# A change to a kernel

A Trainium2 kernel in raw Bass. Each change is traced through the code before it is run; then its result is given, and at the end why.

## The inputs

From the reference program:

~~~python
D_MODEL = 1024
BATCH = 1
SEQ = 2048
DEPTH = 1
CHUNK = 64
NORM_EPS = 1e-6
POOL_WIDTH = D_MODEL // 4
POOL_WINDOWS = (2, 4, 8, 16)
POOL_GROUPS = len(POOL_WINDOWS)
POOL_GROUP_DIM = POOL_WIDTH // POOL_GROUPS
ATTN_HEAD_DIM = 64
ATTN_HEADS = D_MODEL // 256
ATTN_V_DIM = 2 * ATTN_HEAD_DIM
ATTN_QK_WIDTH = ATTN_HEADS * 2 * ATTN_HEAD_DIM
ATTN_V_WIDTH = ATTN_HEADS * ATTN_V_DIM
ROPE_THETA = 10000.0
Q_BLOCK = 128
SSM_WIDTH = D_MODEL // 4
SSM_GROUP_DIM = 16
SSM_GROUPS = SSM_WIDTH // SSM_GROUP_DIM
SSM_STATE = 64
DT_MIN = 0.001
DT_MAX = 0.1
IN_WIDTH = POOL_WIDTH + 2 * ATTN_QK_WIDTH + ATTN_V_WIDTH + SSM_WIDTH
N_BRANCHES = 3
MOE_GROUPS = 4
EXPERTS_PER_GROUP = 8
N_EXPERTS = MOE_GROUPS * EXPERTS_PER_GROUP
TOP_K_EXPERT = 2
EXPERT_FF = 512
MOE_BLOCK = 128
kernel_name = "hybrid_chunk_causal_pool_diffattn_s5_hmoe"
~~~

The reference program's inputs, by name, type and shape:

~~~text
x: float32 [1, 2048, 1024]
c: float32 [1, 1024]
positions: int32 [1, 2048]
ada_w: float32 [1, 1024, 6144]
ada_b: float32 [1, 6144]
norm1_g: float32 [1, 1024]
w_in: float32 [1, 1024, 2048]
pool_w: float32 [1, 4, 64, 64]
pool_scale: float32 [1, 256]
q_norm_g: float32 [1, 64]
k_norm_g: float32 [1, 64]
lambda_q1: float32 [1, 64]
lambda_k1: float32 [1, 64]
lambda_q2: float32 [1, 64]
lambda_k2: float32 [1, 64]
subln_g: float32 [1, 128]
lam_re: float32 [1, 16, 64]
lam_im: float32 [1, 16, 64]
log_dt: float32 [1, 16]
b_re: float32 [1, 16, 64, 16]
b_im: float32 [1, 16, 64, 16]
c_re: float32 [1, 16, 16, 64]
c_im: float32 [1, 16, 16, 64]
d_skip: float32 [1, 256]
glu_w: float32 [1, 256, 256]
glu_b: float32 [1, 256]
proj_a: float32 [1, 256, 1024]
proj_b: float32 [1, 512, 1024]
proj_c: float32 [1, 256, 1024]
gate_w: float32 [1, 1024, 3072]
gate_b: float32 [1, 3072]
w_out: float32 [1, 1024, 1024]
norm2_g: float32 [1, 1024]
router_g_w: float32 [1, 1024, 4]
router_g_b: float32 [1, 4]
router_e_w: float32 [1, 1024, 32]
router_e_b: float32 [1, 32]
moe_w1: float32 [1, 32, 1024, 512]
moe_w3: float32 [1, 32, 1024, 512]
moe_w2: float32 [1, 32, 512, 1024]
~~~

## The kernel

This version passes the check below. Parts that the changes do not touch are left out, as marked.

~~~python
import math
from contextlib import ExitStack
import numpy as np
import concourse.bass as bass
from concourse import mybir
F32 = mybir.dt.float32
F32R = mybir.dt.float32r
I32 = mybir.dt.int32
U32 = mybir.dt.uint32
ALU = mybir.AluOpType
ACT = mybir.ActivationFunctionType
AX = mybir.AxisListType.X
P = 128
T = 2048
D = 1024
KD = D // P
NT = T // P
TB = T // 512
# ... lines 19 to 31 left out
GROUPS = 16
SL = 8
SC = T // SL
# ... lines 35 to 70 left out
class Chain:
    def __init__(self, eng, sem):
        self.eng, self.sem, self.n = eng, sem, 0
    def __call__(self, ins):
        self.n += 1
        ins.then_inc(self.sem, 1)
        self.eng.wait_ge(self.sem, self.n)
KEPT = []
class Stage:
    def __init__(self, nc, name):
        self.nc, self.name, self.ctx, self.sems = nc, name, ExitStack(), []
# ... lines 82 to 85 left out
    def sb(self, name, shape, dt=F32):
        return self.ctx.enter_context(self.nc.sbuf_tensor(f"{self.name}_{name}", shape, dt))
    def ps(self, name, shape):
        return self.ctx.enter_context(self.nc.psum_tensor(f"{self.name}_{name}", shape, F32))
    def sem(self, name):
        s = self.ctx.enter_context(self.nc.semaphore(f"{self.name}_{name}"))
        self.sems.append(s)
        return s
# ... lines 94 to 97 left out
    def end(self):
        for s in self.sems:
            self.nc.sync.sem_clear(s)
        self.nc.all_engine_barrier()
def const(g, name):
    a, b = CONSTS[name]
    return g["consts"][:, a:b]
# ... lines 105 to 120 left out
    first, last = KD, 2 * KD
    slots, placed, owed = [], first, 0
# ... lines 123 to 137 left out
def stage_attention(nc, g, h_hi, h_lo, late_hi, late_lo, wt):
    RING = 3
# ... lines 140 to 153 left out
    with Stage(nc, "att") as s:
# ... lines 155 to 158 left out
        S = s.sb("S", [P, RING, 2, T])
# ... lines 160 to 165 left out
        gb, gcol, lq = g["gate_bias"], g["att_gcol"], g["att_lq"]
# ... lines 167 to 173 left out
        bank = [s.ps(f"bank{i}", [P, 512]) for i in range(8)]
# ... lines 175 to 178 left out
        gate_stored = [s.sem("gate_stored0"), s.sem("gate_stored1")]
        qk_ready = [s.sem(f"qk_ready{i}") for i in range(TB)]
        with nc.Block() as block:
# ... lines 182 to 335 left out
            def _(act):
# ... lines 337 to 376 left out
                for h in range(HEADS):
# ... lines 378 to 416 left out
                    for c in range(4):
                        act.wait_ge(q["o_turned"], 4 * h + c + 1)
                        nc.scalar.activation(S[:, (NT * h + NT - 1) % RING, 0, c * 512:(c + 1) * 512].bitcast(F32R), bank[c][:], ACT.Copy,
                                             scale=gcol[:, 0:1]).then_inc(q["o_placed"], 1)
# ... lines 421 to 425 left out
            def _(dve):
# ... lines 427 to 466 left out
                def lower(c):
                    dve.wait_ge(q["w_high"], c)
                    nc.vector.tensor_tensor(w_lo[c % 2][:].rearrange("p k n -> p (k n)"), raw[:].rearrange("p k n -> p (k n)"),
                                            w_hi[c % 2][:].rearrange("p k n -> p (k n)").bitcast(F32), ALU.subtract).then_inc(q["w_split"], 1)
# ... lines 471 to 523 left out
        s.end()
def cols(nc, sp, to, row, n, sem):
    sp.dma_start(to, row.rearrange("a (k p) -> p (a k)", p=P), allow_slow_non_contiguous=True).then_inc(sem, 16)
def gate_tiles(sb, ctx, wt, gate_bias):
# ... lines 528 to 548 stand in the diff
        sp.dma_start(self.tiles["raw"][:], src[:, :, bass.ds((self.c0 + j) * P, P)]).then_inc(self.raw_ready, 16)
    def load_next(self, sp, j):
        if self.last and j + 2 >= self.count:
            return
        sp.wait_ge(self.w_split, j + 1)
        self.load(sp, j + 2)
    def store(self, sp, u):
        if u % 2 == 0:
            self.load_next(sp, u // 2)
        sp.wait_ge(self.placed, u + 1)
        at = slice(T // 2 + u % 2 * 512, T // 2 + u % 2 * 512 + 512)
        sp.dma_start(self.g["gateT"][bass.ds(self.c0 + u // 2, 1), :, at].rearrange("a p n -> p (a n)"),
                     self.tiles["out"][:, u % 2, :]).then_inc(self.stored[u % 2], 16)
    def wait_all(self, sp):
# ... lines 563 to 570 stand in the diff
        if j >= 1:
            act.wait_ge(self.raw_ready, 16 * j)
        b = (self.ring + j + 1) % 3
        if j >= 2:
            act.wait_ge(self.summed, 2 * (j - 1))
        self.nc.scalar.copy(self.tiles["w_hi"][b][:].rearrange("p k n -> p (k n)"),
                            self.tiles["raw"][:].rearrange("p k n -> p (k n)")).then_inc(self.w_high, 1)
    def lower(self, pool, j):
        pool.wait_ge(self.w_high, j + 1)
        b = (self.ring + j + 1) % 3
        self.nc.gpsimd.tensor_tensor(self.tiles["w_lo"][b][:].rearrange("p k n -> p (k n)"), self.tiles["raw"][:].rearrange("p k n -> p (k n)"),
# ... lines 582 to 593 stand in the diff
        u, k = n // KD, n % KD
        j, high, low = u // 2, self.h_hi[u % 2], self.h_lo[u % 2]
        b = (self.ring + j) % 3
        if k == 0 and u % 2 == 0 and j >= 1:
            pe.wait_ge(self.w_split, j)
        if k == 0 and u >= 2:
            pe.wait_ge(self.placed, u - 1)
        pe.matmul(self.bank[u % 2][:], self.tiles["w_hi"][b][:, k, :], high[:, k, :], start=k == 0, stop=False)
        pe.matmul(self.bank[u % 2][:], self.tiles["w_hi"][b][:, k, :], low[:, k, :], start=False, stop=False)
        mm = pe.matmul(self.bank[u % 2][:], self.tiles["w_lo"][b][:, k, :], high[:, k, :], start=False, stop=k == KD - 1)
        if k == KD - 1:
            mm.then_inc(self.summed, 1)
def stage_pool(nc, g, uc, tiles, h_hi, h_lo):
    with Stage(nc, "pooling") as s:
# ... lines 608 to 614 left out
        bank = [s.ps(f"bank{i}", [P, 512]) for i in range(6)]
        u_ready = [s.sem("u_ready0"), s.sem("u_ready1")]
        small, zeroed, c_ready = s.sem("small"), s.sem("zeroed"), s.sem("c_ready")
        dve_done, pooled, mixed, placed = s.sem("dve_done"), s.sem("pooled"), s.sem("mixed"), s.sem("placed")
        y_high, y_split, y_stored = s.sem("y_high"), s.sem("y_split"), s.sem("y_stored")
        h_ready = s.sem("h_ready")
        fill = GateFill(nc, g, s, tiles, h_hi, h_lo, 0, 3, 0)
        with nc.Block() as block:
            @block.sync
            def _(sp):
# ... lines 625 to 637 left out
                for c in range(2):
# ... lines 639 to 642 left out
                    sp.dma_start(g["y_hi"][:, c, :], ya_hi[:, c, :].bitcast(F32)).then_inc(y_stored, 16)
                    sp.dma_start(g["y_lo"][:, c, :], ya_lo[:, c, :].bitcast(F32)).then_inc(y_stored, 16)
                sp.wait_ge(c_ready, 32)
                fill.wait_all(sp)
                sp.wait_ge(y_stored, 64)
# ... lines 648 to 654 stand in the diff
            def _(pe):
                for n in range(8):
                    c, tb = n // TB, n % TB
# ... lines 658 to 670 left out
            def _(act):
                fill.higher(act, 0)
                for n in range(8):
                    c, tb = n // TB, n % TB
                    if tb == 0:
                        for u in range(3 * c, 3 * c + 3):
                            fill.out(act, u)
                    if n == 0:
                        act.wait_ge(small, 16 * 5)
                    act.wait_ge(mixed, n + 1)
                    at = slice(tb * 512, (tb + 1) * 512)
                    nc.scalar.activation(ya[:, c, at], bank[n % 2][:], ACT.Copy, scale=ps_col[:, c:c + 1]).then_inc(placed, 1)
                    act.wait_ge(placed, n + 1)
                    nc.scalar.copy(ya_hi[:, c, at], ya[:, c, at]).then_inc(y_high, 1)
# ... lines 685 to 714 left out
def stage_ssm(nc, g, uc, ycT, tiles, h_hi, h_lo):
    GU = 4
    LEVELS = (SC - 1).bit_length()
    with Stage(nc, "ssm") as s:
        UY = s.sb("UY", [P, 2, GROUPS, SL * 16])
        B1, B2 = s.sb("B1", [P, GROUPS, 16]), s.sb("B2", [P, GROUPS, 16])
        C1, C2 = s.sb("C1", [P, GROUPS, 16]), s.sb("C2", [P, GROUPS, 16])
# ... lines 722 to 732 left out
        dcol = s.sb("dcol", [P, 2, 2])
        glu = s.sb("glu", [P, 2, 256])
        E = s.sb("E", [P, GU, 2 * SL, 16])
        Et = s.sb("Et", [P, GU, SL, 16])
        M2 = s.sb("M2", [P, GU, SL, 16])
        c1 = s.sb("c1", [P, GU, 16])
        M1 = s.sb("M1", [P, GU, P])
        TT = s.sb("TT", [P, GU, P])
        X = s.sb("X", [P, GU, SC + 1])
        RJ, R, ucp, U = (ycT[:].rearrange("p a n -> p (a n)")[:, i * 1024:(i + 1) * 1024] for i in range(4))
        RJ = RJ.rearrange("p (a b n) -> p a b n", a=2, b=GU)
        R = R.rearrange("p (a b n) -> p a b n", a=2, b=GU)
        ucp = ucp.rearrange("p (a b n) -> p a b n", a=2, b=GU)
        U = U.rearrange("p (b n) -> p b n", b=GU)
        apt = s.sb("apt", [P, 2, LEVELS, GU])
        ycp = s.sb("ycp", [P, 2, 4, P])
        bank = [s.ps(f"bank{i}", [P, 512]) for i in range(6)]
        names = ("small dve_done act_done exped exped2 wrapped sined turned placed c_turned ready "
                 "e_ready u_copied u_turned u_placed m_turned m_placed k_summed k_placed v_summed v_placed "
                 "rj_ready r_ready stepped scanned y_summed y_placed m2_ready y_turned skipped squared "
                 "gated gelued glued opened y_high y_split").split()
# ... lines 754 to 760 stand in the diff
                for j, n in enumerate(("lam_re", "lam_im")):
                    for r in range(2):
                        sp.dma_start(lam[:, j, r * 64:(r + 1) * 64], g[n][0]).then_inc(q["small"], 16)
                sp.dma_start(dt[:], g["log_dt"].broadcast_to([P, GROUPS])).then_inc(q["small"], 16)
# ... lines 765 to 767 left out
                for m, names_ in enumerate((("c_re", "c_im"), ("c_im", "c_re"))):
                    for r in range(2):
                        sp.dma_start(craw[:, m, :, r * 64:(r + 1) * 64],
                                     g[names_[r]][0].rearrange("(h g) c p -> (g c) h p", h=2)).then_inc(q["small"], 16)
                cols(nc, sp, dcol[:, 0, :], g["d_skip"], 2, q["small"])
# ... lines 773 to 785 stand in the diff
                for hc in range(2):
                    for f in range(2):
                        for j0 in range(0, SL, 4):
                            if n >= 4:
                                pe.wait_ge(q["placed"], n - 3)
                            v = uc[:, hc, f * 1024:(f + 1) * 1024].rearrange("p (n j) -> p j n", j=SL)
# ... lines 792 to 798 stand in the diff
                    mm = pe.transpose(bank[4][:, j * 16:(j + 1) * 16], lam[:, j, :], const(g, "ident")[0:16, 0:16])
                mm.then_inc(q["c_turned"], 1)
                for m in range(2):
# ... lines 802 to 809 stand in the diff
                for hc in range(2):
                    for f in range(2):
                        for j0 in range(0, SL, 4):
                            act.wait_ge(q["turned"], n + 1)
                            for j in range(4):
                                ins = nc.scalar.copy(UY[:, f, hc * 8:(hc + 1) * 8, (j0 + j) * 16:(j0 + j + 1) * 16],
# ... lines 816 to 824 stand in the diff
                nc.scalar.activation(t[2][:], t[0][:], ACT.Exp).then_inc(q["exped"], 1)
                act.wait_ge(q["wrapped"], 1)
# ... lines 827 to 833 stand in the diff
                tt, ts = nc.vector.tensor_tensor, nc.vector.tensor_scalar
                link(nc.vector.memset(half_pi[:], math.pi / 2))
                link(nc.vector.memset(E[:], 0.0))
                link(nc.vector.memset(X[:], 0.0))
# ... lines 838 to 887 left out
                link(tt(C2[:], q2[:], ki, ALU.mult))
                link(tt(B1[:], B1[:], C2[:], ALU.add))
                link(tt(B2[:], q2[:], kr, ALU.mult))
                link(tt(C2[:], q1[:], ki, ALU.mult))
                link(tt(B2[:], B2[:], C2[:], ALU.subtract))
# ... lines 893 to 917 stand in the diff
                        def bb(b):
                            return b[:, mine, :].unsqueeze(2).broadcast_to([P, GU, SL, 16])
# ... lines 920 to 1064 stand in the diff
                        return a[:, hc, f * 1024:(f + 1) * 1024].rearrange("p (n i) -> p i n", i=SL)[:, i0:i0 + 4, :]
                    nc.vector.scalar_tensor_tensor(tokens(ycT), tokens(uc), dcol[:, 0, hc:hc + 1],
                                                   bank[n % 4][:].rearrange("p (i n) -> p i n", i=4), ALU.mult, ALU.add).then_inc(q["skipped"], 1)
                dve.wait_ge(q["skipped"], 8)
# ... lines 1069 to 1074 left out
                    nc.vector.tensor_tensor(b, b, y, ALU.mult).then_inc(q["squared"], 1)
# ... lines 1076 to 1080 left out
                    nc.vector.tensor_tensor(y, y, b, ALU.mult).then_inc(q["gelued"], 1)
# ... lines 1082 to 1086 left out
                for n in range(8):
                    c, tb = n % 2, n // 2
                    y = ycT[:, c, tb * 512:(tb + 1) * 512]
                    b = uc[:, c, tb * 512:(tb + 1) * 512]
                    dve.wait_ge(q["opened"], n - n % 2 + 2)
                    dve.wait_ge(q["glued"], n + 1)
                    nc.vector.tensor_tensor(y, y, b, ALU.mult).then_inc(q["ready"], 1)
# ... lines 1094 to 1157 stand in the diff
            "w_hi": [sb(f"w_hi{b}", [P, KD, P], F32R) for b in range(2)],
            "w_lo": [sb(f"w_lo{b}", [P, KD, P], F32R) for b in range(2)]}
def stage_project(nc, g, rooms, h_hi, h_lo, wt):
# ... lines 1161 to 1164 left out
    NC = len(chunks)
    units = [(c, tb) for tb in range(TB) for c in range(2)] + [(c, tb) for c in range(2, NC) for tb in range(TB)]
# ... lines 1167 to 1201 left out
        bank = [s.ps(f"bank{i}", [P, 512]) for i in range(8)]
# ... lines 1203 to 1326 left out
                    nc.gpsimd.tensor_scalar(gcol[:, j:j + 1], gcol[:, j:j + 1], DH ** -0.5, None, ALU.mult).then_inc(q["biased"], 1)
# ... lines 1328 to 1415 left out
                def split(c):
                    act.wait_ge(q["raw_ready"], 16 * (c + 1))
                    if c >= 2:
                        act.wait_ge(q["summed"], chunk_end(c - 2))
                    nc.scalar.copy(w_hi[c % 2][:].rearrange("p k n -> p (k n)"), raw[:].rearrange("p k n -> p (k n)")).then_inc(q["w_high"], 1)
# ... lines 1421 to 1446 left out
                def high(n):
                    m = order[n]
                    act.wait_ge(q["normed"], m + 1)
                    if m >= 2:
                        act.wait_ge(qk_stored[m % 2], 32 * (m // 2))
                    nc.scalar.copy(o_hi[:, m % 2, :].bitcast(F32R), o[:, m % 2, :]).then_inc(q["q_high"], 1)
# ... lines 1453 to 1497 left out
                def split(c):
                    dve.wait_ge(q["w_high"], c + 1)
                    nc.vector.tensor_tensor(w_lo[c % 2][:].rearrange("p k n -> p (k n)"), raw[:].rearrange("p k n -> p (k n)"),
                                            w_hi[c % 2][:].rearrange("p k n -> p (k n)").bitcast(F32), ALU.subtract).then_inc(q["w_split"], 1)
# ... lines 1502 to 1614 left out
def stage_merge_out(nc, g, lg, r):
    NU = KD * TB
    PIECES = 2 * KD
    RAW = 8
# ... lines 1619 to 1624 left out
    with Stage(nc, "out") as s:
        w_hi, w_lo = s.sb("w_hi", [P, KD, D], F32R), s.sb("w_lo", [P, KD, D], F32R)
        y_hi = [s.sb(f"y_hi{b}", [P, KD, 512], F32R) for b in range(2)]
        y_lo = [s.sb(f"y_lo{b}", [P, KD, 512], F32R) for b in range(2)]
        raw = s.sb("raw", [P, RAW, 512])
        bank = [s.ps(f"bank{i}", [P, 512]) for i in range(8)]
        raw_ready = [s.sem(f"raw_ready{i}") for i in range(RAW)]
# ... lines 1632 to 1658 left out
        with ExitStack() as first:
            sg = first.enter_context(nc.sbuf_tensor("out_sg", [P, 3, 3, 512], F32))
            mx = first.enter_context(nc.sbuf_tensor("out_mx", [P, 2, 512], F32))
# ... lines 1662 to 1909 left out
            def _(pool):
                nc.gpsimd.memset(wr[:], 0.0).then_inc(q["zeroed"], 1)
                pool.wait_ge(q["small"], 112)
                for i in range(NT):
                    pool.wait_ge(q["scaled"], i + 1)
                    nc.gpsimd.tensor_tensor(h2[:, i % 2, :], h2[:, i % 2, :], rows[:, 1, :], ALU.add).then_inc(q["shifted"], 1)
# ... lines 1916 to 1953 left out
    R, PW, P13, P2, KS = 5, 1024, 8, 2, 2
# ... lines 1955 to 1967 left out
        ident = const(g, "ident")
# ... lines 1969 to 1997 left out
        ready = {n: s.sem(f"{n}_ready") for n in ("w1", "w3", "w2")}
# ... lines 1999 to 2010 left out
        def raw_2(at, k, first=0, n=PW):
# ... lines 2012 to 2240 left out
                        nc.vector.scalar_tensor_tensor(y[:, part], yb[nh][:], slot_w[:, bass.ds(b, 1)], row[:, part], ALU.mult, ALU.mult).then_inc(q["y_placed"], 1)
# ... lines 2242 to 2387 left out
                pool.sem_inc(q["y_placed"], 2)
# ... lines 2389 to 2406 left out
def program(nc, g):
# ... lines 2408 to 2418 left out
    with ExitStack() as keep:
        def sb(name, shape, dt=F32, ctx=keep):
            return ctx.enter_context(nc.sbuf_tensor(name, shape, dt))
# ... lines 2422 to 2424 left out
        g["gate_bias"], g["att_gcol"] = sb("gate_bias", [P, 3 * KD]), sb("att_gcol", [P, 2])
# ... lines 2426 to 2444 left out
            uc = sb("uc", [P, 2, T], ctx=mixers)
            tiles = gate_tiles(sb, mixers, wt, g["gate_bias"])
            stage_pool(nc, g, uc, tiles, h_hi, h_lo)
            ycT = sb("ycT", [P, 2, T], ctx=mixers)
# ... lines 2449 to 2476 left out
~~~

## The check

Each version is built for the chip and then run in the instruction-level simulator with its race detector on. The run must end, and the outputs must be finite and agree with the reference within bounds. A version can fail by a data race, a semaphore race, a deadlock, NaN or inf, wrong values, a read of memory that it has not written, or a refusal by the build. The simulator fills memory that was never written with NaN and refuses most reads of bytes that still belong to an earlier tile. The race detector takes semaphore waits and drains, with what follows from them, as order. Queue order serves between TensorE's matmuls and transposes, except in the row-tile case below; on another engine it does not order a compute instruction's write after an earlier compute instruction's read, whatever the distance. It also counts as data races, when nothing orders them, two engines on one PSUM bank and 32-partition quadrant, reads included; two matmuls from different row tiles of one tiling mode into one bank and quadrant; and two Pool instructions in which different Q7 cores both read or both write the same 16 partitions, the cores being counted from each operand's start partition. A wait on an engine's compute instruction covers its earlier compute instructions. Most reads of SBUF or PSUM bytes last written under another tensor's name are refused, padding included.

## Change 1, to the kernel above

~~~diff
--- before.py
+++ after.py
@@ -528,21 +528,15 @@
     return {"raw": wt["raw"], "w_hi": wt["w_hi"] + [sb("gw_hi2", [P, KD, P], F32R, ctx)],
             "w_lo": wt["w_lo"] + [sb("gw_lo2", [P, KD, P], F32R, ctx)],
             "out": sb("gate_out", [P, 2, 512], ctx=ctx),
-            "gb": gate_bias,
-            "gbt": sb("gate_gbt", [P, 8], ctx=ctx)}
+            "gb": gate_bias}
 class GateFill:
     def __init__(self, nc, g, sems, tiles, h_hi, h_lo, c0, count, ring, last=False):
         self.nc, self.g, self.tiles, self.h_hi, self.h_lo = nc, g, tiles, h_hi, h_lo
         self.c0, self.count, self.ring, self.last = c0, count, ring, last
-        if isinstance(sems, Stage):
-            self.bank = [sems.ps("gate_bank0", [P, 512]), sems.ps("gate_bank1", [P, 512])]
-            self.raw_ready, self.w_high, self.w_split = sems.sem("raw_ready"), sems.sem("w_high"), sems.sem("w_split")
-            self.summed, self.placed, self.biased = sems.sem("gate_summed"), sems.sem("gate_placed"), sems.sem("biased")
-            self.stored = [sems.sem("gate_stored0"), sems.sem("gate_stored1")]
-        else:
-            self.bank = sems.bank
-            self.raw_ready, self.w_high, self.w_split = sems.raw_ready, sems.w_high, sems.w_split
-            self.summed, self.placed, self.biased, self.stored = sems.summed, sems.placed, sems.biased, sems.stored
+        self.bank = [sems.ps("gate_bank0", [P, 512]), sems.ps("gate_bank1", [P, 512])]
+        self.raw_ready, self.w_high, self.w_split = sems.sem("raw_ready"), sems.sem("w_high"), sems.sem("w_split")
+        self.summed, self.placed = sems.sem("gate_summed"), sems.sem("gate_placed")
+        self.stored = [sems.sem("gate_stored0"), sems.sem("gate_stored1")]
         self.loads = count - 2 if last else count
     def load(self, sp, j):
         src = self.g["gate_w"][0].rearrange("(k p) n -> p k n", p=P)
@@ -563,8 +557,6 @@
         sp.wait_ge(self.raw_ready, 16 * self.loads)
         for b in range(2):
             sp.wait_ge(self.stored[b], 16 * self.count)
-    def take_bias(self, pool):
-        self.nc.gpsimd.tensor_copy(self.tiles["gbt"][:, :self.count], self.tiles["gb"][:, bass.ds(self.c0, self.count)]).then_inc(self.biased, 1)
     def higher(self, act, j):
         if self.last and j + 1 >= self.count:
             return
@@ -582,12 +574,10 @@
                                      self.tiles["w_hi"][b][:].rearrange("p k n -> p (k n)").bitcast(F32), ALU.subtract).then_inc(self.w_split, 1)
     def out(self, act, u):
         act.wait_ge(self.summed, u + 1)
-        if u == 0:
-            act.wait_ge(self.biased, 1)
         if u >= 2:
             act.wait_ge(self.stored[u % 2], 16 * (u // 2))
         self.nc.scalar.activation(self.tiles["out"][:, u % 2, :], self.bank[u % 2][:], ACT.Identity,
-                                  bias=self.tiles["gbt"][:, u // 2:u // 2 + 1]).then_inc(self.placed, 1)
+                                  bias=self.tiles["gb"][:, self.c0 + u // 2:self.c0 + u // 2 + 1]).then_inc(self.placed, 1)
         if u % 2 == 1 and u // 2 + 1 < self.count:
             self.higher(act, u // 2 + 1)
     def group(self, pe, n):
@@ -648,7 +638,6 @@
             @block.gpsimd
             def _(pool):
                 nc.gpsimd.memset(pw[:], 0.0).then_inc(zeroed, 1)
-                fill.take_bias(pool)
                 for j in range(3):
                     fill.lower(pool, j)
             @block.tensor
@@ -754,7 +743,10 @@
         q = {n: s.sem(n) for n in names}
         yc_hi, yc_lo = s.sb("yc_hi", [P, 2, 512], F32R), s.sb("yc_lo", [P, 2, 512], F32R)
         y_stored = [s.sem("y_stored0"), s.sem("y_stored1")]
-        fill_set = GateFill(nc, g, s, tiles, h_hi, h_lo, 3, 4, 0)
+        TURNS = GROUPS // GU
+        G2 = 2 * math.sqrt(2 / math.pi)
+        units = [(hc, f, i0) for hc in range(2) for f in range(2) for i0 in (0, 4)]
+        fill = GateFill(nc, g, s, tiles, h_hi, h_lo, 3, 21, 0, last=True)
         with nc.Block() as block:
             @block.sync
             def _(sp):
@@ -773,13 +765,29 @@
                 cols(nc, sp, dcol[:, 1, :], g["glu_b"], 2, q["small"])
                 sp.dma_start(glu[:], g["glu_w"][0].rearrange("(k p) n -> p k n", p=P)).then_inc(q["small"], 16)
                 for u in range(8):
-                    fill_set.store(sp, u)
-                fill_set.wait_all(sp)
+                    fill.store(sp, u)
+                for tn in range(TURNS):
+                    for u in range(8 + 6 * tn, 14 + 6 * tn):
+                        fill.store(sp, u)
+                for u in range(32, 38):
+                    fill.store(sp, u)
+                for n in range(8):
+                    c, tb = n % 2, n // 2
+                    at = slice(tb * 512, (tb + 1) * 512)
+                    sp.wait_ge(q["y_split"], n + 1)
+                    sp.dma_start(g["y_hi"][:, 6 + c, at], yc_hi[:, n % 2, :].bitcast(F32)).then_inc(y_stored[n % 2], 16)
+                    sp.dma_start(g["y_lo"][:, 6 + c, at], yc_lo[:, n % 2, :].bitcast(F32)).then_inc(y_stored[n % 2], 16)
+                    if n in (4, 6):
+                        fill.store(sp, 36 + n // 2)
+                fill.store(sp, 40)
+                fill.store(sp, 41)
+                fill.wait_all(sp)
+                for b in range(2):
+                    sp.wait_ge(y_stored[b], 128)
             @block.gpsimd
             def _(pool):
-                fill_set.take_bias(pool)
-                for j in range(4):
-                    fill_set.lower(pool, j)
+                for j in range(20):
+                    fill.lower(pool, j)
             @block.tensor
             def _(pe):
                 n = 0
@@ -792,7 +800,7 @@
                             for j in range(4):
                                 mm = pe.transpose(bank[n % 4][:, j * P:(j + 1) * P], v[:, j0 + j, :], const(g, "ident"))
                             mm.then_inc(q["turned"], 1)
-                            fill_set.group(pe, n)
+                            fill.group(pe, n)
                             n += 1
                 pe.wait_ge(q["small"], 16 * 16)
                 for j in range(2):
@@ -802,8 +810,87 @@
                     for hc in range(2):
                         mm = pe.transpose(bank[5][:, (2 * m + hc) * P:(2 * m + hc + 1) * P], craw[:, m, hc, :], const(g, "ident"))
                 mm.then_inc(q["c_turned"], 1)
+                pe.wait_ge(q["placed"], 8)
                 for n in range(KD, 8 * KD):
-                    fill_set.group(pe, n)
+                    fill.group(pe, n)
+                for tn in range(TURNS):
+                    ident = const(g, "ident")
+                    base = (8 + 6 * tn) * KD
+                    pe.wait_ge(q["u_copied"], 2 * tn + 2)
+                    for b in range(2):
+                        for gi in (2 * b, 2 * b + 1):
+                            for f in range(2):
+                                at = (gi % 2) * SC + f * P
+                                mm = pe.transpose(bank[b][:, at:at + P], ucp[:, f, gi, :], ident)
+                        mm.then_inc(q["u_turned"], 1)
+                    for done in range(8):
+                        fill.group(pe, base + done)
+                    pe.wait_ge(q["e_ready"], tn + 1)
+                    for gi in range(GU):
+                        mm = pe.transpose(bank[2][:, gi * P:(gi + 1) * P], E[:, gi, 0:SL, :].rearrange("p s c -> p (s c)"), ident)
+                    mm.then_inc(q["m_turned"], 1)
+                    for done in range(8, 12):
+                        fill.group(pe, base + done)
+                    for gi in range(GU):
+                        for i in range(SL):
+                            at = gi * P + i * 16
+                            mm = pe.matmul(bank[3][:, at:at + 16], E[:, gi, SL - 1 - i:2 * SL - 1 - i, :].rearrange("p s c -> p (s c)"),
+                                           c1[:, gi, :], start=True, stop=True)
+                    mm.then_inc(q["k_summed"], 1)
+                    pe.wait_ge(q["m_placed"], tn + 1)
+                    if tn:
+                        pe.wait_ge(q["y_placed"], 2 * tn)
+                    for b in range(2):
+                        pe.wait_ge(q["u_placed"], 2 * tn + b + 1)
+                        for gi in (2 * b, 2 * b + 1):
+                            mm = pe.matmul(bank[4 + b][:, (gi % 2) * SC:(gi % 2 + 1) * SC], M1[:, gi, :], U[:, gi, :], start=True, stop=True)
+                        mm.then_inc(q["v_summed"], 1)
+                    pe.wait_ge(q["k_placed"], tn + 1)
+                    for lv in range(LEVELS):
+                        by = 1 << lv
+                        for b in range(2):
+                            for done in range(12 + 4 * lv + 2 * b, 14 + 4 * lv + 2 * b):
+                                fill.group(pe, base + done)
+                            pe.wait_ge(q["scanned"], (2 * LEVELS + 2) * tn + 2 * lv + b + 1)
+                            for gi in (2 * b, 2 * b + 1):
+                                pe.wait_ge(q["r_ready"], GU * (LEVELS * tn + lv) + gi + 1)
+                                at = (gi % 2) * SC
+                                mm = pe.matmul(bank[(lv % 2) * 2 + b][:, at:at + SC - by], R[:, lv % 2, gi, :],
+                                               X[:, gi, 1:1 + SC - by], start=True, stop=True)
+                            mm.then_inc(q["stepped"], 1)
+                    for done in range(12 + 4 * LEVELS, 6 * KD):
+                        fill.group(pe, base + done)
+                    pe.wait_ge(q["scanned"], (2 * LEVELS + 2) * (tn + 1))
+                    for f in range(2):
+                        for gi in range(GU):
+                            to = bank[4 + f][:, gi * P:(gi + 1) * P]
+                            pe.matmul(to, U[:, gi, f * P:(f + 1) * P], TT[:, gi, :], start=True, stop=False)
+                            mm = pe.matmul(to, X[:, gi, f * P:(f + 1) * P], M2[:, gi].rearrange("p i c -> p (i c)"),
+                                           start=False, stop=True)
+                        mm.then_inc(q["y_summed"], 1)
+                for n, (hc, f, i0) in enumerate(units):
+                    if n >= 4:
+                        pe.wait_ge(q["skipped"], n - 3)
+                    pe.wait_ge(q["u_copied"], 2 * TURNS + n + 1)
+                    for i in range(4):
+                        mm = pe.transpose(bank[n % 4][:, i * P:(i + 1) * P], ycp[:, n % 2, i, :], const(g, "ident"))
+                    mm.then_inc(q["y_turned"], 1)
+                    fill.group(pe, 32 * KD + 2 * n)
+                    fill.group(pe, 32 * KD + 2 * n + 1)
+                for n in range(34 * KD, 38 * KD):
+                    fill.group(pe, n)
+                pe.wait_ge(q["y_placed"], 2 * TURNS)
+                for n in range(8):
+                    c, tb = n % 2, n // 2
+                    pe.wait_ge(q["gelued"], 4 + tb + 1)
+                    if n >= 2:
+                        pe.wait_ge(q["glued"], n - 1)
+                    for k in range(2):
+                        mm = pe.matmul(bank[4 + n % 2][:], glu[:, k, c * P:(c + 1) * P], ycT[:, k, tb * 512:(tb + 1) * 512],
+                                       start=k == 0, stop=k == 1)
+                    mm.then_inc(q["opened"], 1)
+                    for done in range(38 * KD + 4 * n, 38 * KD + 4 * n + 4):
+                        fill.group(pe, done)
             @block.scalar
             def _(act):
                 n = 0
@@ -816,9 +903,9 @@
                                                      bank[n % 4][:, j * P:(j + 1) * P].rearrange("p (g c) -> p g c", c=16))
                             ins.then_inc(q["placed"], 1)
                             if n == 0:
-                                fill_set.higher(act, 0)
+                                fill.higher(act, 0)
                             n += 1
-                fill_set.out(act, 0)
+                fill.out(act, 0)
                 act.wait_ge(q["small"], 16 * 16)
                 nc.scalar.activation(dt[:], dt[:], ACT.Exp).then_inc(q["exped"], 1)
                 act.wait_ge(q["exped2"], 1)
@@ -827,7 +914,72 @@
                 nc.scalar.activation(t[3][:], t[1][:], ACT.Sin).then_inc(q["sined"], 1)
                 nc.scalar.activation(t[5][:], t[4][:], ACT.Sin, scale=-1.0, bias=half_pi[:]).then_inc(q["sined"], 1)
                 for u in range(1, 8):
-                    fill_set.out(act, u)
+                    fill.out(act, u)
+                for tn in range(TURNS):
+                    mine = slice(tn * GU, (tn + 1) * GU)
+                    if tn == 0:
+                        act.wait_ge(q["placed"], 8)
+                    else:
+                        act.wait_ge(q["u_turned"], 2 * tn)
+                        act.wait_ge(q["k_summed"], tn)
+                    nc.scalar.copy(ucp[:], UY[:, :, mine, :]).then_inc(q["u_copied"], 1)
+                    nc.scalar.copy(c1[:], C1[:, mine, :]).then_inc(q["u_copied"], 1)
+                    for b in range(2):
+                        act.wait_ge(q["u_turned"], 2 * tn + b + 1)
+                        nc.scalar.copy(U[:, 2 * b:2 * b + 2, :].rearrange("p g n -> p (g n)"), bank[b][:]).then_inc(q["u_placed"], 1)
+                    fill.out(act, 8 + 6 * tn)
+                    act.wait_ge(q["m2_ready"], tn + 1)
+                    for lv in range(LEVELS):
+                        if lv in (2, 4, 6):
+                            fill.out(act, 8 + 6 * tn + lv // 2)
+                        for gi in range(GU):
+                            if LEVELS * tn + lv >= 2:
+                                act.wait_ge(q["r_ready"], GU * (LEVELS * tn + lv - 2) + gi + 1)
+                            nc.scalar.activation(RJ[:, lv % 2, gi, :], const(g, "swap"), ACT.Copy,
+                                                 scale=apt[:, 1, lv, gi:gi + 1]).then_inc(q["rj_ready"], 1)
+                    fill.out(act, 12 + 6 * tn)
+                    fill.out(act, 13 + 6 * tn)
+                    for f in range(2):
+                        act.wait_ge(q["y_summed"], 2 * tn + f + 1)
+                        nc.scalar.copy(UY[:, f, mine, :], bank[4 + f][:].rearrange("p (g n) -> p g n", g=GU)).then_inc(q["y_placed"], 1)
+                act.wait_ge(q["y_placed"], 2 * TURNS)
+                for n, (hc, f, i0) in enumerate(units):
+                    if n >= 2:
+                        act.wait_ge(q["y_turned"], n - 1)
+                    for i in range(4):
+                        ins = nc.scalar.copy(ycp[:, n % 2, i, :].rearrange("p (g c) -> p g c", c=16),
+                                             UY[:, f, hc * 8:(hc + 1) * 8, (i0 + i) * 16:(i0 + i + 1) * 16])
+                    ins.then_inc(q["u_copied"], 1)
+                    if n == 6:
+                        fill.out(act, 32)
+                fill.out(act, 33)
+                for n in range(8):
+                    c, tb = n // 4, n % 4
+                    b = uc[:, c, tb * 512:(tb + 1) * 512]
+                    act.wait_ge(q["squared"], n + 1)
+                    nc.scalar.activation(b, b, ACT.Sigmoid, scale=G2).then_inc(q["gated"], 1)
+                    if n in (2, 5):
+                        fill.out(act, 34 + n // 3)
+                fill.out(act, 36)
+                fill.out(act, 37)
+                def high(n):
+                    c, tb = n % 2, n // 2
+                    act.wait_ge(q["ready"], n + 1)
+                    if n >= 2:
+                        act.wait_ge(y_stored[n % 2], 32 * (n // 2))
+                    nc.scalar.copy(yc_hi[:, n % 2, :], ycT[:, c, tb * 512:(tb + 1) * 512]).then_inc(q["y_high"], 1)
+                for n in range(8):
+                    c, tb = n % 2, n // 2
+                    act.wait_ge(q["opened"], n + 1)
+                    act.wait_ge(q["gelued"], 4 * c + tb + 1)
+                    nc.scalar.activation(uc[:, c, tb * 512:(tb + 1) * 512], bank[4 + n % 2][:], ACT.Sigmoid,
+                                         bias=dcol[:, 1, c:c + 1]).then_inc(q["glued"], 1)
+                    if n >= 1:
+                        high(n - 1)
+                    if n in (2, 4, 6):
+                        fill.out(act, 37 + n // 2)
+                high(7)
+                fill.out(act, 41)
             @block.vector
             def _(dve):
                 link = Chain(dve, q["dve_done"])
@@ -893,25 +1045,8 @@
                 dve.wait_ge(q["c_turned"], 2)
                 link(ts(C1[:].rearrange("p g c -> p (g c)"), bank[5][:, 0:256], const(g, "upper"), -1.0, ALU.mult, ALU.mult))
                 link(ts(C2[:].rearrange("p g c -> p (g c)"), bank[5][:, 256:512], -1.0, None, ALU.mult))
-        s.end()
-        with nc.Fori(0, GROUPS // GU) as turn:
-            fill = GateFill(nc, g, fill_set, tiles, h_hi, h_lo, turn * 3 + 7, 3, 1)
-            with nc.Block() as block:
-                mine = bass.ds(turn * GU, GU)
-                @block.sync
-                def _(sp):
-                    for u in range(6):
-                        fill.store(sp, u)
-                    fill.wait_all(sp)
-                @block.gpsimd
-                def _(pool):
-                    fill.take_bias(pool)
-                    for j in range(3):
-                        fill.lower(pool, j)
-                @block.vector
-                def _(dve):
-                    link = Chain(dve, q["dve_done"])
-                    tt = nc.vector.tensor_tensor
+                for tn in range(TURNS):
+                    mine = slice(tn * GU, (tn + 1) * GU)
                     def by_power(out, tmp, p2, b1, b2, sem):
                         def pb(r):
                             return p2[:, r, mine, :].unsqueeze(3).broadcast_to([P, GU, SL, 16])
@@ -920,145 +1055,39 @@
                         link(tt(out, pb(0), bb(b1), ALU.mult))
                         link(tt(tmp, pb(1), bb(b2), ALU.mult))
                         tt(out, out, tmp, ALU.add).then_inc(sem, 1)
+                    if tn:
+                        dve.wait_ge(q["m2_ready"], tn)
+                        dve.wait_ge(q["k_summed"], tn)
                     by_power(E[:, :, 0:SL, :], Et[:], prev, B1, B2, q["e_ready"])
+                    if tn:
+                        dve.wait_ge(q["rj_ready"], GU * LEVELS * tn)
+                        dve.wait_ge(q["r_ready"], GU * LEVELS * tn)
+                        dve.wait_ge(q["y_summed"], 2 * tn)
                     link(nc.vector.tensor_copy(apt[:], ap[:, :, :, mine]))
-                    dve.wait_ge(q["e_ready"], 1)
+                    dve.wait_ge(q["e_ready"], tn + 1)
                     by_power(M2[:], Et[:], pfwd, C1, C2, q["m2_ready"])
-                    dve.wait_ge(q["m_turned"], 1)
+                    dve.wait_ge(q["m_turned"], tn + 1)
                     nc.vector.tensor_copy(M1[:].rearrange("p g n -> p (g n)"), bank[2][:]).then_inc(q["m_placed"], 1)
-                    dve.wait_ge(q["k_summed"], 1)
+                    dve.wait_ge(q["k_summed"], tn + 1)
                     nc.vector.tensor_copy(TT[:].rearrange("p g n -> p (g n)"), bank[3][:]).then_inc(q["k_placed"], 1)
                     for b in range(2):
-                        dve.wait_ge(q["v_summed"], b + 1)
+                        dve.wait_ge(q["v_summed"], 2 * tn + b + 1)
                         nc.vector.tensor_copy(X[:, 2 * b:2 * b + 2, 1:], bank[4 + b][:].rearrange("p (g n) -> p g n", g=2)).then_inc(q["scanned"], 1)
                     for lv in range(LEVELS):
                         if lv >= 2:
-                            dve.wait_ge(q["stepped"], 2 * lv - 2)
+                            dve.wait_ge(q["stepped"], 2 * (LEVELS * tn + lv) - 2)
                         for gi in range(GU):
-                            dve.wait_ge(q["rj_ready"], GU * lv + gi + 1)
+                            dve.wait_ge(q["rj_ready"], GU * (LEVELS * tn + lv) + gi + 1)
                             nc.vector.scalar_tensor_tensor(R[:, lv % 2, gi, :], const(g, "ident"), apt[:, 0, lv, gi:gi + 1],
                                                            RJ[:, lv % 2, gi, :], ALU.mult, ALU.add).then_inc(q["r_ready"], 1)
                         by = 1 << lv
                         for b in range(2):
-                            dve.wait_ge(q["stepped"], 2 * lv + b + 1)
-                            dve.wait_ge(q["scanned"], 2 * lv + b + 1)
+                            dve.wait_ge(q["stepped"], 2 * (LEVELS * tn + lv) + b + 1)
+                            dve.wait_ge(q["scanned"], (2 * LEVELS + 2) * tn + 2 * lv + b + 1)
                             gs = slice(2 * b, 2 * b + 2)
                             tt(X[:, gs, 1 + by:], X[:, gs, 1 + by:],
                                bank[(lv % 2) * 2 + b][:].rearrange("p (g n) -> p g n", g=2)[:, :, :SC - by], ALU.add).then_inc(q["scanned"], 1)
-                @block.scalar
-                def _(act):
-                    nc.scalar.copy(ucp[:], UY[:, :, mine, :]).then_inc(q["u_copied"], 1)
-                    nc.scalar.copy(c1[:], C1[:, mine, :]).then_inc(q["u_copied"], 1)
-                    for b in range(2):
-                        act.wait_ge(q["u_turned"], b + 1)
-                        nc.scalar.copy(U[:, 2 * b:2 * b + 2, :].rearrange("p g n -> p (g n)"), bank[b][:]).then_inc(q["u_placed"], 1)
-                    fill.higher(act, 0)
-                    fill.out(act, 0)
-                    act.wait_ge(q["m2_ready"], 1)
-                    for lv in range(LEVELS):
-                        if lv in (2, 4, 6):
-                            fill.out(act, lv // 2)
-                        for gi in range(GU):
-                            if lv >= 2:
-                                act.wait_ge(q["r_ready"], GU * (lv - 2) + gi + 1)
-                            nc.scalar.activation(RJ[:, lv % 2, gi, :], const(g, "swap"), ACT.Copy,
-                                                 scale=apt[:, 1, lv, gi:gi + 1]).then_inc(q["rj_ready"], 1)
-                    fill.out(act, 4)
-                    fill.out(act, 5)
-                    for f in range(2):
-                        act.wait_ge(q["y_summed"], f + 1)
-                        nc.scalar.copy(UY[:, f, mine, :], bank[4 + f][:].rearrange("p (g n) -> p g n", g=GU)).then_inc(q["y_placed"], 1)
-                @block.tensor
-                def _(pe):
-                    ident = const(g, "ident")
-                    done = 0
-                    pe.wait_ge(q["u_copied"], 2)
-                    for b in range(2):
-                        for gi in (2 * b, 2 * b + 1):
-                            for f in range(2):
-                                at = (gi % 2) * SC + f * P
-                                mm = pe.transpose(bank[b][:, at:at + P], ucp[:, f, gi, :], ident)
-                        mm.then_inc(q["u_turned"], 1)
-                    for done in range(8):
-                        fill.group(pe, done)
-                    pe.wait_ge(q["e_ready"], 1)
-                    for gi in range(GU):
-                        mm = pe.transpose(bank[2][:, gi * P:(gi + 1) * P], E[:, gi, 0:SL, :].rearrange("p s c -> p (s c)"), ident)
-                    mm.then_inc(q["m_turned"], 1)
-                    for done in range(8, 12):
-                        fill.group(pe, done)
-                    for gi in range(GU):
-                        for i in range(SL):
-                            at = gi * P + i * 16
-                            mm = pe.matmul(bank[3][:, at:at + 16], E[:, gi, SL - 1 - i:2 * SL - 1 - i, :].rearrange("p s c -> p (s c)"),
-                                           c1[:, gi, :], start=True, stop=True)
-                    mm.then_inc(q["k_summed"], 1)
-                    pe.wait_ge(q["m_placed"], 1)
-                    for b in range(2):
-                        pe.wait_ge(q["u_placed"], b + 1)
-                        for gi in (2 * b, 2 * b + 1):
-                            mm = pe.matmul(bank[4 + b][:, (gi % 2) * SC:(gi % 2 + 1) * SC], M1[:, gi, :], U[:, gi, :], start=True, stop=True)
-                        mm.then_inc(q["v_summed"], 1)
-                    pe.wait_ge(q["k_placed"], 1)
-                    for lv in range(LEVELS):
-                        by = 1 << lv
-                        for b in range(2):
-                            for done in range(12 + 4 * lv + 2 * b, 14 + 4 * lv + 2 * b):
-                                fill.group(pe, done)
-                            pe.wait_ge(q["scanned"], 2 * lv + b + 1)
-                            for gi in (2 * b, 2 * b + 1):
-                                pe.wait_ge(q["r_ready"], GU * lv + gi + 1)
-                                at = (gi % 2) * SC
-                                mm = pe.matmul(bank[(lv % 2) * 2 + b][:, at:at + SC - by], R[:, lv % 2, gi, :],
-                                               X[:, gi, 1:1 + SC - by], start=True, stop=True)
-                            mm.then_inc(q["stepped"], 1)
-                    for done in range(12 + 4 * LEVELS, 6 * KD):
-                        fill.group(pe, done)
-                    pe.wait_ge(q["scanned"], 2 * LEVELS + 2)
-                    for f in range(2):
-                        for gi in range(GU):
-                            to = bank[4 + f][:, gi * P:(gi + 1) * P]
-                            pe.matmul(to, U[:, gi, f * P:(f + 1) * P], TT[:, gi, :], start=True, stop=False)
-                            mm = pe.matmul(to, X[:, gi, f * P:(f + 1) * P], M2[:, gi].rearrange("p i c -> p (i c)"),
-                                           start=False, stop=True)
-                        mm.then_inc(q["y_summed"], 1)
-            s.end()
-        G2 = 2 * math.sqrt(2 / math.pi)
-        fill_end = GateFill(nc, g, fill_set, tiles, h_hi, h_lo, 19, 5, 1, last=True)
-        with nc.Block() as block:
-            units = [(hc, f, i0) for hc in range(2) for f in range(2) for i0 in (0, 4)]
-            @block.tensor
-            def _(pe):
-                for n, (hc, f, i0) in enumerate(units):
-                    if n >= 4:
-                        pe.wait_ge(q["skipped"], n - 3)
-                    pe.wait_ge(q["u_copied"], n + 1)
-                    for i in range(4):
-                        mm = pe.transpose(bank[n % 4][:, i * P:(i + 1) * P], ycp[:, n % 2, i, :], const(g, "ident"))
-                    mm.then_inc(q["y_turned"], 1)
-                    fill_end.group(pe, 2 * n)
-                    fill_end.group(pe, 2 * n + 1)
-                for n in range(2 * KD, 6 * KD):
-                    fill_end.group(pe, n)
-                for n in range(8):
-                    c, tb = n % 2, n // 2
-                    pe.wait_ge(q["gelued"], 4 + tb + 1)
-                    if n >= 2:
-                        pe.wait_ge(q["glued"], n - 1)
-                    for k in range(2):
-                        mm = pe.matmul(bank[4 + n % 2][:], glu[:, k, c * P:(c + 1) * P], ycT[:, k, tb * 512:(tb + 1) * 512],
-                                       start=k == 0, stop=k == 1)
-                    mm.then_inc(q["opened"], 1)
-                    for done in range(6 * KD + 4 * n, 6 * KD + 4 * n + 4):
-                        fill_end.group(pe, done)
-            @block.gpsimd
-            def _(pool):
-                fill_end.take_bias(pool)
-                for j in range(4):
-                    fill_end.lower(pool, j)
-            @block.vector
-            def _(dve):
-                link = Chain(dve, q["dve_done"])
+                dve.wait_ge(q["r_ready"], GU * LEVELS * TURNS)
                 for n, (hc, f, i0) in enumerate(units):
                     dve.wait_ge(q["y_turned"], n + 1)
                     def tokens(a):
@@ -1094,64 +1123,6 @@
                     if n >= 1:
                         low(n - 1)
                 low(7)
-            @block.sync
-            def _(sp):
-                for u in range(6):
-                    fill_end.store(sp, u)
-                for n in range(8):
-                    c, tb = n % 2, n // 2
-                    at = slice(tb * 512, (tb + 1) * 512)
-                    sp.wait_ge(q["y_split"], n + 1)
-                    sp.dma_start(g["y_hi"][:, 6 + c, at], yc_hi[:, n % 2, :].bitcast(F32)).then_inc(y_stored[n % 2], 16)
-                    sp.dma_start(g["y_lo"][:, 6 + c, at], yc_lo[:, n % 2, :].bitcast(F32)).then_inc(y_stored[n % 2], 16)
-                    if n in (4, 6):
-                        fill_end.store(sp, 4 + n // 2)
-                fill_end.store(sp, 8)
-                fill_end.store(sp, 9)
-                fill_end.wait_all(sp)
-                for b in range(2):
-                    sp.wait_ge(y_stored[b], 128)
-            @block.scalar
-            def _(act):
-                for n, (hc, f, i0) in enumerate(units):
-                    if n >= 2:
-                        act.wait_ge(q["y_turned"], n - 1)
-                    for i in range(4):
-                        ins = nc.scalar.copy(ycp[:, n % 2, i, :].rearrange("p (g c) -> p g c", c=16),
-                                             UY[:, f, hc * 8:(hc + 1) * 8, (i0 + i) * 16:(i0 + i + 1) * 16])
-                    ins.then_inc(q["u_copied"], 1)
-                    if n == 1:
-                        fill_end.higher(act, 0)
-                    if n == 6:
-                        fill_end.out(act, 0)
-                fill_end.out(act, 1)
-                for n in range(8):
-                    c, tb = n // 4, n % 4
-                    b = uc[:, c, tb * 512:(tb + 1) * 512]
-                    act.wait_ge(q["squared"], n + 1)
-                    nc.scalar.activation(b, b, ACT.Sigmoid, scale=G2).then_inc(q["gated"], 1)
-                    if n in (2, 5):
-                        fill_end.out(act, 2 + n // 3)
-                fill_end.out(act, 4)
-                fill_end.out(act, 5)
-                def high(n):
-                    c, tb = n % 2, n // 2
-                    act.wait_ge(q["ready"], n + 1)
-                    if n >= 2:
-                        act.wait_ge(y_stored[n % 2], 32 * (n // 2))
-                    nc.scalar.copy(yc_hi[:, n % 2, :], ycT[:, c, tb * 512:(tb + 1) * 512]).then_inc(q["y_high"], 1)
-                for n in range(8):
-                    c, tb = n % 2, n // 2
-                    act.wait_ge(q["opened"], n + 1)
-                    act.wait_ge(q["gelued"], 4 * c + tb + 1)
-                    nc.scalar.activation(uc[:, c, tb * 512:(tb + 1) * 512], bank[4 + n % 2][:], ACT.Sigmoid,
-                                         bias=dcol[:, 1, c:c + 1]).then_inc(q["glued"], 1)
-                    if n >= 1:
-                        high(n - 1)
-                    if n in (2, 4, 6):
-                        fill_end.out(act, 5 + n // 2)
-                high(7)
-                fill_end.out(act, 9)
         s.end()
 def weight_tiles(sb):
     return {"raw": sb("w_raw", [P, KD, P]),
~~~

### Trace

1. The diff, in order.
- `gate_tiles` drops `gbt`. `GateFill` always makes its own banks and semaphores and has no `biased`.
- `take_bias` goes. `out` reads its bias from `gb[:, c0+u//2]`.
- `stage_pool` loses its `take_bias` call.
- `stage_ssm` has one `fill` (c0 3, count 21, ring 0, last) in place of `fill_set`, the loop's `fill` and `fill_end`.
- SP stores units 0..41 in one stream. Pool runs `lower` 0..19.
- PE, ACT and DVE each hold setup, four unrolled turns and the tail in one Block. Waits become cumulative. The `Fori`, two Block ends and the `s.end()` calls between them go. Tiles touched include E, Et, M1, M2, TT, X, c1, apt, ucp, U, R, RJ, UY; banks 0–5.

2. Bias. `gate_bias` is `[P, 3 * KD]`, 24 columns, and the highest index is 3+20 = 23. A [P,1] SBUF bias on an ACTIVATE is legal. The removed Pool copy read `gb` at the start of the block with no wait, and ACT now reads the same bytes. Does any wait on `biased` remain? Both the wait and the increment are gone together, so nothing hangs there.

3. Fill counts. `loads` = 19. `load_next(j)` loads for j = 0..18, which is 19 loads, so `wait_all` asks 304 and gets it. `higher` runs for j = 0 explicitly, then 1..20 from `out` of odd u, with j = 20 returning: 20 highs against 20 `lower` calls. Buffers: `higher(4)` writes slot 5%3 = 2, last used by chunk 2, after `summed` ≥ 6, which is chunk 2's second unit. `higher(19)` writes slot 2, used by chunk 17, after `summed` ≥ 36. These counts close.

4. Unit numbering. PE groups: 0..7, 8..63, then base 64 + 48·tn. With SC = 256, LEVELS = 8: 8 + 4 + 32 + 4 = 48 per turn, ending at 256 = 32·8. Then 256..271, 272..303, and 304..335 = 42·8. ACT `out`: 0, 1..7, then 8, 9, 10, 11, 12, 13 in turn 0, 26..31 in turn 3, then 32, 33, 34, 35, 36, 37, 38, 39, 40, 41. SP: 0..7, 8..31, 32..37, 38 and 39 after n = 4 and 6, 40, 41. All contiguous.

5. Could the tail hang? `out(40)` at n = 6 needs `stored[0]` ≥ 320, so store 38, which SP issues after `y_split` ≥ 5. That needs `high(4)`, which ACT ran at n = 5. It moves on.

6. Turn-to-turn reuse on DVE, tn = 1. E is rewritten after `k_summed` ≥ 1, and PE's E transposes come earlier on the same queue, so both reads are covered. Et: `m2_ready` ≥ 1 covers the previous add that read it. M2: `y_summed` ≥ 2. apt: `rj_ready` ≥ 32 and `r_ready` ≥ 32. X: `v_summed` ≥ 3, and PE reached that only after `scanned` ≥ 18 and its own earlier M2/X matmuls. R at lv 0 and 1 has no `stepped` wait: is PE still reading R from levels 6 and 7? The same `v_summed` wait stands behind those matmuls, so it is closed.

7. PSUM. Turn 0 transposes into banks 0 and 1, and ACT's UY copies of banks 0–3 are covered by `pe.wait_ge(q["placed"], 8)`. Bank 4/5: DVE's setup reads precede `m_placed` ≥ 1, for which PE waits. In turn 1, bank 4/5 wait for `y_placed` ≥ 2. Banks 0–3 wait through `scanned` ≥ 18 before `y_summed`. In the tail `pe.wait_ge(q["y_placed"], 2 * TURNS)` covers banks 4/5. No collision found.

8. ACT in the turns. ucp at tn = 1 waits `u_turned` ≥ 2. c1 waits `k_summed` ≥ 1. U waits `u_turned`, later on PE's queue than the matmuls that read U. RJ waits `r_ready`, two levels back. Those write-after-read cases close.

9. Now what the removed barrier carried from setup into turn 0. On ACT:
`nc.scalar.copy(c1[:], C1[:, mine, :])`
Who writes C1? On DVE, after `dve.wait_ge(q["c_turned"], 2)`:
`link(ts(C1[:].rearrange(...), bank[5][:, 0:256], const(g, "upper"), -1.0, ALU.mult, ALU.mult))`
Its increment goes to `dve_done`, for which only DVE's own Chain waits. The question is whether any ACT wait before the copy follows this write.

10. ACT's waits, in order: `turned` (PE); those of `out(0)`; `small` (DMA); `exped2` and `wrapped` (from DVE in setup); then `out(1)`..`out(7)`, and at tn == 0 only `act.wait_ge(q["placed"], 8)`, which is ACT's own count. `wrapped` must come before the C1 write: ACT issues the `Sin` activations after it, and the C2 products with `ki`, which still use C2 as scratch, precede the two C writes in DVE's order; DVE's consumption of the sines is in the part left out. Even taken loosely, `wrapped` is not incremented by the `ts` that writes C1, nor by a later DVE instruction shown; the printed lines after that `ts` go straight to the C2 write and `by_power`.

11. Transitively: `out(u)` waits `summed` and `stored`. PE's groups 8..63 wait only `w_split` (Pool) and the fill's `placed` (ACT). Pool waits `w_high` (ACT) alone. SP's stores wait the fill's `placed` and `w_split`. PE before turn 0 waits `turned`'s bank reuse, `small` and `placed`. None waits for DVE: PE's first DVE wait, `e_ready` ≥ 1, comes after `u_copied` ≥ 2, which is itself incremented by the C1 copy. So no path leads from the DVE write of C1 to the ACT read.

12. Earlier it was ordered by the end of the first Block and `s.end()`, with its `all_engine_barrier`. Both are gone at that point. The Trainium skill's overview says engines run in parallel and synchronize only through semaphores, so nothing else closes it.

13. How does it show? PE has 56 groups of three 512-column matmuls before `out(7)`, roughly 36 µs at about 216 ns each, so DVE's small setup operations may well finish first and the values may come out right. If DVE is late, the copy may meet unwritten bytes of C1. Either way the pair is unordered, and between DVE and ACT the detector takes only waits and drains, with what follows from them, as order.

14. Remaining places. M2 reads C1 and C2 on DVE itself, after links. The tail's ycT writes over RJ, R, ucp and U are covered by `r_ready` ≥ 128 and `y_turned`. UY reads follow `y_placed` ≥ 8.

15. Weighing: one fault, present on every schedule as a missing order: ACT's first `c1` copy of C1 against DVE's write of C1. A read of unwritten bytes is possible only with a late DVE. The forecast is a data race.

Verdict before the run: it fails with a data race (chance of passing: 5 in 100).

### Result

The version failed with a data race.

~~~text
RaceCondition: Single-core race (core 0)
READ(ssm_C1) without proper synchronization with prior op WRITE(ssm_C1) which is DVE instruction #1283, but this READ is only synchronized with DVE instructions through #1154.
Prior Instruction I-14685 : DVE TensorScalarPtr wait:S[ssm_c_turned]>=2 out=[dt.float32@ssm_C1_set:[[256, 128], [1, 256]]] in=[dt.float32@ssm_bank5_set:[[512, 128], [1, 256]], dt.float32@consts_set+1154:[[1365, 128], [1, 1]], -1] op0=AluOpType.mult reverse0=False op1=AluOpType.mult reverse1=False apply_transpose=False is_tensor_scalar_addr=False is_scalar_tensor_tensor=False is_tensor_tensor_scan=False negate_second_output=False  update:S[ssm_dve_done]++1
Current Instruction I-13849 : ACT TensorCopy out=[dt.float32@ssm_c1_set:[[64, 128], [1, 64]]] in=[dt.float32@ssm_C1_set:[[256, 128], [1, 64]]]  update:S[ssm_u_copied]++1
~~~

## Trying a fix

Steps 9 to 11 found it: DVE #1283 is the `ts` into `ssm_C1`, and ACT's copy into `ssm_c1` is ordered only through DVE #1154. ACT must wait for a DVE increment made after that write; `e_ready` ≥ 1 is one, and needs nothing from ACT's turns.

~~~diff
--- before.py
+++ after.py
@@ -920,4 +920,5 @@
                     if tn == 0:
                         act.wait_ge(q["placed"], 8)
+                        act.wait_ge(q["e_ready"], 1)
                     else:
                         act.wait_ge(q["u_turned"], 2 * tn)
~~~

The first `e_ready` increment comes from the last add of `by_power` on E, later on DVE than the C1 write, so the copy is ordered after it. DVE reaches it at turn 0 without `u_copied` or any turn output, so no cycle appears: PE's setup and ACT's sines come earlier. Later turns read the same finished C1. The remaining risk is another lost order from the removed barriers that this first message hid; the printed reuse waits look closed. Chance of passing: 84 in 100.

The patched version passed the check.

The run confirms that ordering the first `c1` copy after the C1 write suffices for this check; it was not run on a chip. The patch cures the fault, with more order than the pair needs: the wait also holds the `ucp` copy, which reads only `UY`, and lasts through the C2 write and E's `by_power`. Some overlap at turn 0 is given up. The wait could stand between the two copies.

## Why change 1 failed

The deciding rule comes from the message and from the Trainium skill's overview: engines run in parallel and synchronize only through semaphores, so a count on the reader's own engine gives no order with another engine's write. In the passing kernel the first Block's end and `s.end()`, with `all_engine_barrier`, stood between the two. On a chip the copy could take whatever bytes C1 held before that write if DVE were late. Not run.

The trace in hindsight. The forecast was right, with the right cause. Steps 9 to 11 decided it, and they hold. Recounted: 19 loads, 20 highs, groups ending at 336 = 42·8, 48 groups per turn, `scanned` 18 per turn; all agree. The product in step 13 is right, but its 216 ns is the gap measured for bf16 matmuls, while the weight tiles here are float32r, so the 36 µs is only an estimate; the missing order does not rest on it.

Step 10 rested on left-out lines for `wrapped`; the message's #1154 against #1283 settles that ACT's tie to DVE ends before the C1 write. The patched version leaves the other turn-to-turn waits as they were and passed, which supports steps 6 to 8 for the check.

To carry over. When Blocks with a barrier between them are merged into one, list each tile that both parts touch with at least one write, and each PSUM bank that two engines touch. For each pair that queue order does not serve (it serves between TensorE's matmuls and transposes, row tiles apart), find the wait or explicit drain that orders the later access after the earlier one. A wait may be on that access or, where that access is a compute instruction's, on a later compute instruction of its engine, directly or through other engines; a count raised by the waiting engine itself adds no order with another engine.
